# A change to a kernel

A Trainium2 kernel in raw Bass. Each change is traced through the code before it is run; then its result is given, and at the end why.

## The inputs

From the reference program:

~~~python
D_MODEL = 2048
BATCH = 1
SEQ = 256
DEPTH = 1
DEC_BATCH = 8
DEC_SEQ = 1
PAST_LEN = 2048
PAGE_SIZE = 128
N_MEM = 256
CHUNK = 128
GMLP_GROUPS = 6
GMLP_GROUP_DIM = 128
GMLP_WIDTH = GMLP_GROUPS * GMLP_GROUP_DIM
POOL_WINDOWS = (2, 4, 8, 16)
POOL_GROUPS = len(POOL_WINDOWS)
POOL_GROUP_DIM = 192
POOL_WIDTH = POOL_GROUPS * POOL_GROUP_DIM
POOL_STATE = max(POOL_WINDOWS) - 1
XA_HEADS = 4
XA_HEAD_DIM = 128
XA_WIDTH = XA_HEADS * XA_HEAD_DIM
N_BRANCHES = 3
IN_WIDTH = 2 * GMLP_WIDTH + POOL_WIDTH + XA_WIDTH + N_BRANCHES * D_MODEL
SPLITS = (GMLP_WIDTH, 2 * GMLP_WIDTH, 2 * GMLP_WIDTH + POOL_WIDTH,
          2 * GMLP_WIDTH + POOL_WIDTH + XA_WIDTH)
N_EXPERT_GROUPS = 4
EXPERTS_PER_GROUP = 8
N_EXPERTS = N_EXPERT_GROUPS * EXPERTS_PER_GROUP
TOP_K = 2
D_EXPERT = 512
EPS = 1e-6
kernel_name = "hybrid_gmlp_pool_memxattn_hmoe_step"
_drawn_inputs = setup_inputs
def setup_inputs(seed: int = 0) -> dict:
    key = jax.random.key(seed)
    ks = iter(jax.random.split(key, 48))
    f32 = jnp.float32
    def nrm(shape, scale):
        return jax.random.normal(next(ks), shape, f32) * scale
    def gain(shape):
        return 1.0 + 0.05 * jax.random.normal(next(ks), shape, f32)
    G, E = N_EXPERT_GROUPS, EXPERTS_PER_GROUP
    return {
        "x_prompt": nrm((BATCH, SEQ, D_MODEL), 1.0),
        "x_sample": nrm((DEC_BATCH, DEC_SEQ, D_MODEL), 1.0),
        "mem_prompt": nrm((BATCH, N_MEM, D_MODEL), 1.0),
        "cache_mem_k": nrm((DEPTH, DEC_BATCH, N_MEM, XA_HEADS, XA_HEAD_DIM), 1.0),
        "cache_mem_v": nrm((DEPTH, DEC_BATCH, N_MEM, XA_HEADS, XA_HEAD_DIM), 1.0),
        "state_pool": nrm((DEPTH, DEC_BATCH, POOL_STATE, POOL_WIDTH), 1.0),
        "g_mix": gain((DEPTH, D_MODEL)),
        "w_in": nrm((DEPTH, D_MODEL, IN_WIDTH), D_MODEL ** -0.5),
        "ln_v_g": gain((DEPTH, GMLP_WIDTH)),
        "ln_v_b": nrm((DEPTH, GMLP_WIDTH), 0.02),
        "w_s": nrm((DEPTH, GMLP_GROUPS, CHUNK, CHUNK), CHUNK ** -0.5),
        "b_s": gain((DEPTH, GMLP_GROUPS, CHUNK)),
        "w_pool": nrm((DEPTH, POOL_GROUPS, POOL_GROUP_DIM, POOL_GROUP_DIM), POOL_GROUP_DIM ** -0.5),
        "pool_scale": gain((DEPTH, POOL_WIDTH)),
        "g_mem": gain((DEPTH, D_MODEL)),
        "w_mkv": nrm((DEPTH, D_MODEL, 2 * XA_WIDTH), D_MODEL ** -0.5),
        "w_br_a": nrm((DEPTH, GMLP_WIDTH, D_MODEL), GMLP_WIDTH ** -0.5),
        "w_br_b": nrm((DEPTH, POOL_WIDTH, D_MODEL), POOL_WIDTH ** -0.5),
        "w_br_c": nrm((DEPTH, XA_WIDTH, D_MODEL), XA_WIDTH ** -0.5),
        "w_o": nrm((DEPTH, D_MODEL, D_MODEL), D_MODEL ** -0.5),
        "g_ffn": gain((DEPTH, D_MODEL)),
        "w_rg": nrm((DEPTH, D_MODEL, G), D_MODEL ** -0.5),
        "b_rg": nrm((DEPTH, G), 0.01),
        "w_re": nrm((DEPTH, G, D_MODEL, E), D_MODEL ** -0.5),
        "b_re": nrm((DEPTH, G, E), 0.01),
        "w_gate": nrm((DEPTH, G, E, D_MODEL, D_EXPERT), D_MODEL ** -0.5),
        "w_up": nrm((DEPTH, G, E, D_MODEL, D_EXPERT), D_MODEL ** -0.5),
        "w_down": nrm((DEPTH, G, E, D_EXPERT, D_MODEL), D_EXPERT ** -0.5),
        "g_final": gain((D_MODEL,)),
    }
def setup_inputs(seed=0):
    import zlib
    import numpy as np
    out = dict(_drawn_inputs(seed))
    spreads = {}
    factors = {'ln_v_b': 2.935, 'b_re': 8.39}
    for name, (base, spread) in spreads.items():
        noise = np.random.default_rng([zlib.crc32(name.encode()), seed]).standard_normal(out[name].shape)
        drawn = base * np.exp(spread * noise) if base else spread * noise
        out[name] = __import__('jax').numpy.asarray(drawn.astype(out[name].dtype))
    for name, factor in factors.items():
        out[name] = (out[name] * factor).astype(out[name].dtype)
    return out
~~~

## The kernel

This version passes the check below. Parts that the changes do not touch are left out, as marked.

~~~python
import concourse.bass as bass
from concourse import mybir
from contextlib import ExitStack
F32 = mybir.dt.float32
F32R = mybir.dt.float32r
I32 = mybir.dt.int32
ALU = mybir.AluOpType
ACT = mybir.ActivationFunctionType
AX = mybir.AxisListType
P = 128
D = 2048
KT = D // P
TP, TS = 256, 8
T = TP + TS
TILES = ((0, P), (P, P), (TP, TS))
NM = 256
NH, DH = 4, 128
GG = 6
BW = GG * P
PG = 192
WINDOWS = (2, 4, 8, 16)
NST = 15
PAD = 16
NG, NE = 4, 8
NX = NG * NE
DE = 512
EPS = 1e-6
SCALE = float(DH) ** -0.5
CAP = 32
EPR = 4
ROUNDS = NX // EPR
CHUNK = 4096
CC = CHUNK // KT
FAR = 10000.0
N_MKV, N_Z, N_GRP = 8, 22, 8
N_OUT = N_Z + 8 * N_GRP
N_UNIT = N_MKV + N_OUT + KT
PIECES = 2
Z_COLS = (768, 1024, 1280, 2304, 2560, 1536, 1792, 2048, 0, 256, 512)
GATE_COL = 2816
Z_V, Z_Q, Z_P, Z_U, Z_G = 8, 14, 18, 24, 30
Z_O = Z_G + 6 * N_GRP
Z_END = Z_O + 16
EARLY = (2, 3, 1, 9, 4)
CPR = 24
CREDIT = 8
PAIRS = CPR // 2
PAIR_SLOT = [4, 3, 0, 1, 2] * 2 + [0, 1]
HIGH_FIRST = (True, False, False, False, True)
SINGLES = 10
STAGED = 6
FIRST_PLACE = {c: c for c in range(6)} | {c: c - 1 for c in range(7, 11)} | {c: c - 11 for c in range(11, 21)} | {21: 4, 22: 5, 23: 6}
# ... lines 53 to 58 stand in the diff
    _n += count
    return _n - count
A_R = _span(1)
A_VR = _span(2)
A_RM = _span(1)
A_VN = _span(6)
A_SC, A_HO = [0] * NH, [0] * NH
A_SC[0] = _span(1)
A_SC[1] = _span(1)
A_SS = _span(1)
A_HO[0] = _span(1)
A_ST = _span(1)
A_SC[2] = _span(1)
A_HO[1] = _span(1)
A_SC[3] = _span(1)
A_SO = _span(1)
A_HO[2] = _span(1)
A_OT = _span(1)
A_HO[3] = _span(1)
A_MX = _span(5)
A_PL = _span(6)
A_O = _span(KT)
A_LT = _span(1)
A_POS = _span(1)
A_E = _n
AUX, TURN = 5, 4
JPR = 22
BR_PARTS = ((12, 16), (0, 6), (6, 12))
JOB_LATE, JOB_PW, JOB_H, JOB_NEXT, JOB_S = 8, 11, 12, 13, (14, 17, 20)
S0, G0 = 32, 64
ACC = ((0, P, 0, P), (0, P, P, P), (S0, S0 + TS, TP - S0, S0 + TS))
HRING = 4
LG = 36
POOL_IN = ((0, 1), (0, 1, 2), (1, 2), (3, 4), (3, 4, 5), (4, 5))
N_PB = sum(len(ks) for ks in POOL_IN)
def branch_kernel(nc, io, outs):
    (x_prompt, x_sample, x_cols, mem_prompt, mem_cols, k_cols, cache_v, state_cols, gain_cols, dense_units, ln_v_g, ln_v_b,
     w_s_cols, b_s, pool_blocks, router_cols, b_rg, b_re, expert_chunks, g_final) = io
    (y_prompt, y_sample, new_k, new_v, new_st_p, new_st_s, new_gv) = outs
    ctx = ExitStack()
    with ctx:
        def sb(name, n, dt=F32):
            return ctx.enter_context(nc.sbuf_tensor(name, [P, n], dt))
        def sem(name):
            return ctx.enter_context(nc.semaphore(name))
        arena = -(-nc.sbuf_base // 32) * 32
        ring = sb("ring", 4 * CHUNK + P)
        x_all = sb("x_all", 3 * D)
        trunk = sb("trunk", 3 * KT * T)
        side = sb("side", 17424 + CHUNK)
        ident = sb("ident", P)
        small = sb("small", 304)
        npass_i = sb("npass_i", 1, I32)
        bank = [ctx.enter_context(nc.psum_tensor(f"bank{i}", [P, 512], F32)) for i in range(8)]
        def view(t, at, *dims):
            n = 1
            for d in dims:
                n *= d
            v = t[:, at:at + n]
            if len(dims) == 1:
                return v
            names = "abc"[:len(dims)]
            pat = f"p ({' '.join(names)}) -> p {' '.join(names)}"
            return v.rearrange(pat, **dict(zip(names, dims)))
        x = view(x_all, 0, 3, D)
        brT = view(trunk, KT * T, KT, T)
        memT = view(trunk, 2 * KT * T, KT, NM)
        xT = view(x_all, 0, KT, T)
        x_rows = view(trunk, 0, 2, D)
        mem_rows = view(trunk, 2 * KT * T, 2, D)
        mem_squares = view(trunk, KT * T + 2 * BW, D)
# ... lines 130 to 133 left out
        at = 0
        xs_rows, squares = view(side, 0, D), view(side, D, D)
# ... lines 136 to 143 left out
        at = 4096
# ... lines 145 to 185 left out
        TRUNK0 = 4 * CHUNK + P + 3 * D
# ... lines 187 to 200 left out
        pair = [view(ring, 0, 2 * CHUNK), view(ring, UNIT0, 2 * CHUNK), view(trunk, 0, 2 * CHUNK),
                view(side, 4096, 2 * CHUNK), view(side, 12544, 2 * CHUNK)]
        def place(c):
            s = PAIR_SLOT[c // 2]
            return s, ((c % 2 == 1) != HIGH_FIRST[s]) * CHUNK
        stage = view(trunk, 2 * CHUNK, CHUNK)
        def words(c, n0, n1, first):
# ... lines 208 to 210 left out
            return pair[s][:, at + n0:at + n1]
# ... lines 212 to 214 left out
        hs, h = view(side, 2048, 512), view(side, 2048, 4, P)
        hT = view(side, 3072, 4, P)
        PwT = view(side, 3784, T)
        at = 2048
# ... lines 219 to 254 left out
        at = 12288
# ... lines 256 to 263 left out
        at = 12544 + 2 * CHUNK
# ... lines 265 to 274 left out
        acc2 = view(trunk, 2 * CHUNK, 2, D)
        xgT = view(side, 0, KT, P)
        P01 = trunk[:, CHUNK + 3 * D + KT * P:].rearrange("p (t e c) -> p t e c", t=3, e=EPR)
        P01f = view(trunk, CHUNK + 3 * D + KT * P, 3, P)
        g_row = x_all[G0:G0 + 1, 2 * D:3 * D]
        g_sb = view(side, 2 * P, 1536)
        hrow = x_all.rearrange("p (t j c) -> p t j c", t=3, j=KT)
        def acc(t, c0, c1):
            return acc2[:, t, c0:c1] if t < 2 else x[S0:S0 + TS, 2, c0:c1]
# ... lines 284 to 287 left out
        one_d, ss_part, slot_rms = view(small, 230, 1), view(small, 231, 3), view(small, 234, 1)
        ssm, ssx, ssh = view(small, 60, 2), view(small, 62, 3), view(small, 65, 3)
        ssk = view(small, 136, 3, KT)
        eps_col, ssf, ss_most = view(small, 244, 1), view(small, 245, 3), view(small, 248, 3)
        ssh4 = view(small, 259, 3, 4)
# ... lines 293 to 302 left out
        full = [sem(f"pair{i}_full") for i in range(5)]
        second_in, last_in = [sem(f"second{q}_in") for q in range(PAIRS - 1)], sem("last_in")
# ... lines 305 to 313 left out
        aux_ready, aux_done = sem("aux_ready"), sem("aux_done")
# ... lines 315 to 336 left out
        e_used, p_ready, p_step, silu_done, h_ready, y_ready = (
            sem("e_used"), sem("p_ready"), sem("p_step"), sem("silu_done"), sem("h_ready"), sem("y_ready"))
        sq_done, f_var, f_sqrt, f_rms = sem("sq_done"), sem("f_var"), sem("f_sqrt"), sem("f_rms")
# ... lines 340 to 349 left out
        def pair_fills(q):
            return sum(16 for k in range(q + 1) if PAIR_SLOT[k] == PAIR_SLOT[q])
        def round_fills(q):
            return sum(16 for k in range(PAIRS) if PAIR_SLOT[k] == PAIR_SLOT[q])
        units_v = dense_units.rearrange("m p n -> p m n")
        chunk_v = expert_chunks.rearrange("r c p n -> p c r n")
        pair_v = expert_chunks.rearrange("r (q t) p n -> r q (t p n)", t=2).rearrange("r q (p m) -> p q r m", p=P)
# ... lines 357 to 361 left out
        def _(sp):
# ... lines 363 to 440 left out
            with sp.Fori(0, N_GRP - 1) as g:
                for u in range(2, 10):
                    sp.wait_ge(*lo_after(N_Z + u - 2, g))
                    if u == 6:
                        sp.sem_inc(sp_step, 1)
                    unit_load(sp, bass.ds(g * 8 + (N_MKV + N_Z + u), 1), u % 2)
            def residual(k):
                sp.dma_start(hcol[:, k % HRING:k % HRING + 2, :], x_cols[:, k:k + 2, :]).then_inc(xcol_in[k // 2 % 2], 16)
            def words_of(c, n0, n1, round_of, signal, first=False):
                at = place(c)[1]
                src = chunk_v[:, c, round_of, n0:n1] if c // 2 == PAIRS - 1 else pair_v[:, c // 2, round_of, at + n0:at + n1]
                sp.dma_start(words(c, n0, n1, first).rearrange("p (o n) -> p o n", o=1), src).then_inc(signal, 16)
            def one_load(c, round_of, first=False):
                words_of(c, 0, CHUNK, round_of, second_in[c // 2] if c % 2 else full[PAIR_SLOT[c // 2]], first)
            def first_load(c):
                if c % 2 == 0 and pair_fills(c // 2) > 16:
                    sp.wait_ge(full[PAIR_SLOT[c // 2]], pair_fills(c // 2) - 16)
                if c < CPR - 1:
# ... lines 459 to 462 left out
            def pair_load(q, round_of):
                s = PAIR_SLOT[q]
                if q < PAIRS - 1:
                    sp.sem_inc(second_in[q], 16)
                    sp.dma_start(pair[s].rearrange("p (o n) -> p o n", o=1), pair_v[:, q, round_of, :]).then_inc(full[s], 16)
                else:
                    one_load(2 * q, round_of)
                    words_of(2 * q + 1, 0, CHUNK // 2, round_of, last_in)
                    words_of(2 * q + 1, CHUNK // 2, CHUNK, round_of, half_full)
            for n in range(N_OUT - 6, N_OUT + 16):
                next_unit(N_MKV + n)
                if n == N_OUT - 6:
                    sp.wait_ge(aux_done, A_PL + 6)
                    sp.dma_start(wr, router_cols).then_inc(router_in, 16)
                    sp.dma_start(lgb[:, 0:NG], row(b_rg[0], P)).then_inc(router_in, 16)
                    sp.dma_start(lgb[:, NG:36], row(b_re[0].rearrange("g e -> (g e)"), P)).then_inc(router_in, 16)
                    first_load(0)
                if n == N_OUT - 4:
                    residual(0)
                    residual(2)
                if n >= N_OUT:
                    k = n - N_OUT
                    if k == 3:
                        sp.wait_ge(merged, 2 + 2 * N_GRP)
                    if k >= 6 and k % 2 == 0:
                        sp.wait_ge(aux_ready, A_O + k - 4)
                        sp.wait_ge(lg_ready, k // 2 - 2)
                        residual(k - 2)
                    if k == 2:
                        sp.wait_ge(x_zero, 1)
                        sp.dma_start(g_row, g_final.rearrange("(o n) -> o n", o=1)).then_inc(gfin_in, 16)
                    if 3 <= k < 3 + 2 * len(EARLY) and k % 2:
                        first_load(EARLY[k // 2 - 1])
            sp.wait_ge(aux_ready, A_O + KT - 4)
            sp.wait_ge(lg_ready, KT // 2 - 2)
            residual(KT - 2)
            for half, signal in ((0, half0_full), (1, second_in[2])):
                sp.wait_ge(*lo_after(N_OUT + 14 + half))
                words_of(5, half * (CHUNK // 2), (half + 1) * (CHUNK // 2), slice(0, 1), signal, True)
            sp.wait_ge(z_ready, Z_END - 1)
            first_load(7)
            sp.wait_ge(z_ready, Z_END)
            for c in (STAGED, 8, 10):
                first_load(c)
            sp.wait_ge(rows_last, 1)
            sp.dma_start(x[S0:S0 + TS, 2, :], x[0:TS, 2, :]).then_inc(acc2_in, 16)
            sp.wait_ge(np_ready, 1)
            npass = sp.value_load(npass_i[0:1, 0:1], min_val=1, max_val=9)
            def pair_after(q, p, base, of_round):
                if p is not None:
                    sp.wait_ge(e_used, base + (p + 1))
                pair_load(q, of_round)
            def ones_after(q, p, base, of_round):
                for i in range(2):
                    if p is not None:
                        sp.wait_ge(e_used, base + (p + i))
                    one_load(2 * q + i, of_round)
            def first_after(c, p):
                sp.wait_ge(e_used, CREDIT + (p + 1))
                first_load(c)
            for c in range(11, 21):
                first_after(c, c - 11 if c < 17 else c - 10)
            for c in (21, 22, 23):
                first_after(c, c - 6)
            for q, p in ((0, 12), (1, 14), (4, 20), (2, 22), (3, 23)):
                pair_after(q, p, CREDIT, slice(1, 2))
            with sp.Fori(0, npass) as k:
# ... lines 530 to 538 stand in the diff
                for q in range(LAST_PAIR + 1, PAIRS - 1):
                    ones_after(q, FREED_BY[q], last, slice(ROUNDS - 1, ROUNDS))
                pair_after(11, FREED_BY[11], last, slice(ROUNDS - 1, ROUNDS))
                with sp.If(k < npass - 1):
                    for q in range(5):
                        ones_after(q, AHEAD[q], last, slice(0, 1))
                    base = (k + 1) * (ROUNDS * CPR) + CREDIT
                    for q in range(5, 10):
                        ones_after(q, FREED_BY[q], base, slice(0, 1))
                    pair_after(10, FREED_BY[10], base, slice(0, 1))
                    for q in (0, 1):
                        pair_after(q, AHEAD[q], base, slice(1, 2))
                    pair_after(11, FREED_BY[11], base, slice(0, 1))
                    for q in (2, 3, 4):
                        pair_after(q, AHEAD[q], base, slice(1, 2))
                sp.nop()
            for i in range(4):
                t, cols = i // 2, slice(i % 2 * 1024, (i % 2 + 1) * 1024)
                sp.wait_ge(y_final, i + 1)
                if i == 3:
                    sp.wait_ge(ya_final, 1)
                sp.dma_start(y_prompt[0, t * P:(t + 1) * P, cols], acc2[:, t, cols]).then_inc(y_out, 16)
            sp.wait_ge(y_final, 5)
            sp.wait_ge(ya_final, 2)
            sp.dma_start(y_sample[:, 0, :], acc(2, 0, D)).then_inc(y_out, 16)
            sp.wait_ge(y_out, 80)
        @block.gpsimd
        def _(pool):
            nc.gpsimd.memset(ident[:, :], 0.0).then_inc(pool_chain, 1)
            pool.wait_ge(pool_chain, 1)
            nc.gpsimd.affine_select(out=ident[:, :], in_=ident[:, :], compare_op=ALU.not_equal, fill=1.0, base=0,
                                    pattern=[[-1, P]], channel_multiplier=1).then_inc(id_ok, 1)
            nc.gpsimd.memset(ones_0, 1.0).then_inc(ones_ok, 1)
            nc.gpsimd.memset(spread_g, 0.0).then_inc(spread_ok, 1)
            pool.wait_ge(spread_ok, 1)
            nc.gpsimd.memset(spread_g[G0:G0 + 1, :], 1.0).then_inc(spread_ok, 1)
            pool.wait_ge(spread_ok, 2)
            pool.wait_ge(z_ready, N_MKV)
            nc.gpsimd.memset(ppad_flat, 0.0).then_inc(zero_ok, 1)
            nc.gpsimd.memset(qpad_flat, 0.0).then_inc(zero_ok, 1)
            nc.gpsimd.iota(rc, pattern=[[0, 4], [1, 16]], base=1, channel_multiplier=0,
                           allow_small_or_imprecise_dtypes=True).then_inc(rc_ok, 1)
            pool.wait_ge(const_in, 32)
            nc.gpsimd.affine_select(out=wsT, in_=wsT, compare_op=ALU.is_ge, fill=0.0, base=0,
                                    pattern=[[0, GG], [1, P]], channel_multiplier=-1).then_inc(wsT_ok, 1)
            pool.wait_ge(aux_ready, A_SO + 1)
            nc.gpsimd.memset(x[:, 2, :], 0.0).then_inc(x_zero, 1)
            pool.wait_ge(router_in, 48)
            nc.gpsimd.tensor_tensor(wr, wr, gffnr.unsqueeze(2).to_broadcast([P, KT, 36]), ALU.mult).then_inc(wr_ok, 1)
            pool.wait_ge(br_ready, 2 * N_GRP)
            pool.wait_ge(merged, 2 + 2 * N_GRP)
            nc.gpsimd.memset(lgT, 0.0).then_inc(lt_ok, 1)
            nc.gpsimd.tensor_tensor(fold, ident[:, 0:LG], ident[:, 64:64 + LG], ALU.add).then_inc(lt_ok, 1)
            nc.gpsimd.memset(shift[0:TS, 0:S0], 0.0).then_inc(shift_ok, 1)
            nc.gpsimd.tensor_copy(shift[0:TS, S0:S0 + TS], ident[0:TS, 0:TS]).then_inc(shift_ok, 1)
            nc.gpsimd.memset(comb, 0.0).then_inc(tri_ok, 1)
            nc.gpsimd.memset(sel4, 0.0).then_inc(tri_ok, 1)
            nc.gpsimd.iota(cut2, pattern=[[1, NE]], base=2 - (NE - 1), channel_multiplier=0,
                           allow_small_or_imprecise_dtypes=True).then_inc(tri_ok, 1)
            nc.gpsimd.iota(cut1, pattern=[[1, NE]], base=1 - (NE - 1), channel_multiplier=0,
                           allow_small_or_imprecise_dtypes=True).then_inc(tri_ok, 1)
            nc.gpsimd.iota(cidx, pattern=[[1, CAP]], base=0, channel_multiplier=0,
                           allow_small_or_imprecise_dtypes=True).then_inc(tri_ok, 1)
            nc.gpsimd.iota(rev, pattern=[[-1, NE]], base=NE, channel_multiplier=0,
                           allow_small_or_imprecise_dtypes=True).then_inc(tri_ok, 1)
            nc.gpsimd.iota(thr, pattern=[[CAP, 9]], base=0, channel_multiplier=0,
                           allow_small_or_imprecise_dtypes=True).then_inc(tri_ok, 1)
# ... lines 606 to 609 left out
            nc.gpsimd.memset(PwT, 0.0).then_inc(y_ready, 1)
# ... lines 611 to 614 left out
        def _(act):
# ... lines 616 to 624 left out
            def hi_piece(b, p):
                js = slice(p * KT // PIECES, (p + 1) * KT // PIECES)
                nc.scalar.activation(w_hi[b][:, js, :], raw[b][:, js, :], ACT.Copy).then_inc(hi_done, 1)
# ... lines 628 to 634 left out
            def mem_high(q):
                act.wait_ge(mem_in[q], 16)
                for j in range(4 * q, 4 * q + 4):
                    nc.scalar.activation(mem_hi[:, j, :], memT[:, j, :], ACT.Copy, scale=gmemc[:, j:j + 1]).then_inc(mem_hi_done, 1)
            def take_kv(n):
                next_hi(n)
                if n < NH:
                    nc.scalar.activation(kT[:, n, :], take_z(n)[:, 0:NM], ACT.Copy).then_inc(z_done, 1)
                else:
                    act.sem_inc(z_done, 1)
            def row_sums(rows, n, i, out=squares):
                link(nc.scalar.activation(out[0:n, :], rows, ACT.Square, accum_out=ss_all[0:n, i:i + 1]))
            def xn_high(q):
                act.wait_ge(xn_done, q + 1)
                js = slice(4 * q, 4 * q + 4)
                nc.scalar.activation(xn_hi[:, js, :], xT[:, js, :], ACT.Copy).then_inc(xn_hi_done, 1)
            act.wait_ge(ss_zero, 3)
            nc.scalar.activation(small[:, 228:229], eps_col, ACT.Sqrt)
# ... lines 653 to 671 left out
            nc.scalar.activation(rx, ssx, ACT.Sqrt, scale=1.0 / D, bias=eps_col).then_inc(x_sqrt, 1)
# ... lines 673 to 682 left out
            def row_squares(k):
                act.wait_ge(aux_ready, A_O + k + 1)
                ps = bank[2 + (A_O + k + TURN) % AUX]
                for t, (_, n) in enumerate(TILES):
                    nc.scalar.activation(sq_rows[0:n, t, :], ps[0:n, t * P:(t + 1) * P], ACT.Square, scale=D ** -0.5,
                                         accum_out=ssk[0:n, t, k:k + 1]).then_inc(sq_blk, 1)
            def exp_head(hd):
# ... lines 690 to 693 left out
                for t in range(2):
                    ins = nc.scalar.activation(Pp[hd % 2][t],
                                               ps[:, t * NM:(t + 1) * NM], ACT.Exp, bias=negm[:, hd, t:t + 1],
                                               scale=SCALE, accum_out=rs[:, hd, t:t + 1])
# ... lines 698 to 700 left out
            def exp_sample():
                act.wait_ge(negm_ready, 3)
                nc.scalar.activation(Ps, bank[2 + (A_SS + TURN) % AUX][:, 0:NM], ACT.Exp, bias=snegm,
                                     scale=SCALE, accum_out=srs).then_inc(exp_done, 1)
            def probs_columns(hd):
# ... lines 706 to 708 left out
                nc.scalar.activation(PpT_flat[hd % 2], bank[7][:, :], ACT.Copy).then_inc(ht_done, 1)
# ... lines 710 to 712 left out
            def take_q(n):
                next_hi(n)
                nc.scalar.activation(qT[:, n - Z_Q, :], take_z(n)[:, 0:T], ACT.Copy).then_inc(z_done, 1)
            def take_p(n):
                next_hi(n)
                nc.scalar.activation(pT[:, n - Z_P, PAD:PAD + T], take_z(n)[:, 0:T], ACT.Copy).then_inc(z_done, 1)
# ... lines 719 to 730 left out
            nc.scalar.activation(rm, ssm, ACT.Sqrt, scale=1.0 / D, bias=eps_col).then_inc(mem_sqrt, 1)
# ... lines 732 to 736 left out
            exp_head(0)
            exp_head(1)
            take_p(Z_P + 1)
            exp_sample()
            take_p(Z_P + 2)
            probs_columns(0)
            take_p(Z_P + 3)
            probs_columns(1)
            exp_head(2)
            take_p(Z_P + 4)
            exp_head(3)
            act.wait_ge(ln_var, 1)
            nc.scalar.activation(lvar, lvar, ACT.Sqrt).then_inc(ln_sqrt, 1)
            take_p(Z_P + 5)
            probs_columns(2)
            take_u(Z_U)
            probs_columns(3)
            for n in range(Z_U + 1, Z_G):
                take_u(n)
            act.wait_ge(aux_done, A_MX + 5)
            act.wait_ge(gv_out, 16)
            def gate_unit(g, u):
                used = (z_ready, g * 6 + (Z_G + u + 1)) if u < 6 else (br_ready, g * 2 + (u - 5))
                split_hi(u % 2, raw_count(N_Z + u + 2, g), used)
                if u < 2:
                    act.wait_ge(merged, g * 2 + (u + 1))
                if u < 6:
                    nc.scalar.activation(sg[:, u % 2, u // 2, :], bank[u % 2][:, 0:T], ACT.Sigmoid).then_inc(z_done, 1)
            def branch_high(i):
                j0, j1 = BR_PARTS[i]
                nc.scalar.activation(br_hi[:, j0:j1, :], brT[:, j0:j1, :], ACT.Copy).then_inc(br_hi_done, 1)
            for u in range(8):
                gate_unit(0, u)
                if u == 1:
                    act.wait_ge(aux_done, A_PL + 6)
                    act.wait_ge(kv_out, 48)
                    act.wait_ge(st_out, 32)
                if 1 <= u < 4:
                    branch_high(u - 1)
            with act.Fori(1, N_GRP) as g:
                for u in range(8):
                    gate_unit(g, u)
            nc.scalar.activation(rm, rm, ACT.Sqrt)
            for k in range(KT):
                if k + 2 < KT:
                    split_hi(k % 2, raw_count(N_OUT + k + 2), (z_ready, Z_O + k + 1))
                if k < KT - 1:
                    row_squares(k)
            act.wait_ge(lg_ready, KT // 2)
            act.wait_ge(lt_ok, 1)
            nc.scalar.activation(lgT[64:64 + LG, :], bank[7][64:64 + LG, 0:T], ACT.Copy).then_inc(lgt_ready, 1)
            act.wait_ge(h_var, 1)
            nc.scalar.activation(rh, ssh, ACT.Sqrt, bias=eps_col).then_inc(h_sqrt, 1)
            act.wait_ge(aux_ready, A_O + KT)
            ps = bank[2 + (A_O + KT - 1 + TURN) % AUX]
            act.wait_ge(x_zero, 1)
            nc.scalar.activation(x[0:TS, 2, D - P:D], ps[0:TS, 2 * P:3 * P], ACT.Copy)
            nc.scalar.activation(x[:, 0:2, D - P:D], ps[:, 0:2 * P].rearrange("p (t c) -> p t c", t=2),
                                 ACT.Copy).then_inc(rows_last, 1)
            act.wait_ge(lg_exp_in, 1)
            nc.scalar.activation(r4[0], r4[0], ACT.Exp).then_inc(lg_exp, 1)
            act.wait_ge(z_ready, Z_END)
            act.wait_ge(lg_exp_in, 2)
            nc.scalar.activation(r1[5], r1[5], ACT.Exp).then_inc(lg_exp, 1)
            act.wait_ge(e_used, CREDIT + STAGED + 1)
            for t in range(2):
# ... lines 803 to 828 stand in the diff
                nc.scalar.activation(y[p0:p1, 0, :], bank[2 + t][p0:p1, :], ACT.Square, scale=D ** -0.5,
                                     accum_out=ssf[p0:p1, t:t + 1]).then_inc(fin_sq, 1)
                act.wait_ge(fin_sq, t + 1)
                nc.scalar.activation(rx[p0:p1, t:t + 1], ssf[p0:p1, t:t + 1], ACT.Sqrt,
                                     bias=ss_most[p0:p1, t:t + 1]).then_inc(f_sqrt, 1)
            act.wait_ge(f_rms, 2)
            nc.scalar.activation(acc2[:, 1, 1024:1536], acc2[:, 1, 1024:1536], ACT.Copy, scale=rx[:, 1:2]).then_inc(ya_final, 1)
            act.wait_ge(f_rms, 3)
            nc.scalar.activation(acc(2, 0, 1536), acc(2, 0, 1536), ACT.Copy, scale=rx[S0:S0 + TS, 2:3]).then_inc(ya_final, 1)
        @block.vector
        def _(dve):
            chain = [0]
            def link(ins):
                chain[0] += 1
                ins.then_inc(dve_chain, 1)
                dve.wait_ge(dve_chain, chain[0])
            def take(job):
                dve.wait_ge(aux_ready, job + 1)
                return bank[2 + (job + TURN) % AUX]
            V = nc.vector
            nc.vector.memset(small[:, 60:68], 1.0).then_inc(ss_zero, 1)
            V.memset(pT[:, :, 0:PAD], 0.0).then_inc(pad_ok, 1)
            V.memset(small[:, 259:271], 1.0).then_inc(ss_zero, 1)
            V.memset(one_d, 1.0 / D).then_inc(pad_ok, 1)
            V.memset(eps_col, EPS).then_inc(ss_zero, 1)
            V.memset(small[:, 288:296], 1.0).then_inc(sq_done, 1)
            V.memset(rx, 1.0).then_inc(merged, 2)
            V.memset(rm, 1.0).then_inc(e_used, CREDIT)
            def split_lo(n, g=0, pieces=range(PIECES)):
                for p in pieces:
                    js = slice(p * KT // PIECES, (p + 1) * KT // PIECES)
                    dve.wait_ge(hi_done, g * (8 * PIECES) + (PIECES * (N_MKV + n) + p + 1))
                    V.tensor_tensor(w_lo[n % 2][:, js, :], raw[n % 2][:, js, :], w_hi[n % 2][:, js, :],
                                    ALU.subtract).then_inc(lo_done, 1)
            def mem_low(q):
                for j in range(4 * q, 4 * q + 4):
                    dve.wait_ge(mem_hi_done, j + 1)
                    V.scalar_tensor_tensor(out=mem_lo[:, j, :], in0=memT[:, j, :], scalar=gmemc[:, j:j + 1],
                                           in1=mem_hi[:, j, :], op0=ALU.mult, op1=ALU.subtract).then_inc(mem_ready, 1)
            def root_diag(root, i0, i1):
                link(V.reciprocal(r_all[:, i0:i1], r_all[:, i0:i1]))
                dve.wait_ge(id_ok, 1)
                for i in range(i0, i1):
                    V.tensor_scalar(diag[:, i, :], ident[:, :], r_all[:, i:i + 1], None, ALU.mult).then_inc(dg0_ready, 1)
            def xn_scale(q):
                ps = take(A_R)
                for j in range(4 * q, 4 * q + 4):
                    ins = V.scalar_tensor_tensor(out=xT[:, j, :], in0=xT[:, j, :], scalar=gmixc[:, j:j + 1],
                                                 in1=ps[:, 0:T], op0=ALU.mult, op1=ALU.mult)
                    if j == KT - 1:
                        ins.then_inc(aux_done, 1)
                        dve.wait_ge(aux_done, A_R + 1)
                        ins = dve.nop()
                ins.then_inc(xn_done, 1)
            def xn_low(q):
                dve.wait_ge(xn_hi_done, q + 1)
                js = slice(4 * q, 4 * q + 4)
                V.tensor_tensor(xn_lo[:, js, :], xT[:, js, :], xn_hi[:, js, :], ALU.subtract).then_inc(xn_ready, 1)
            split_lo(-8, pieces=(0,))
            dve.wait_ge(gcol_in, 16)
            mem_low(0)
            mem_low(1)
            split_lo(-8, pieces=(1,))
            mem_low(2)
            mem_low(3)
            split_lo(-7)
# ... lines 895 to 931 left out
            for t, (_, n) in enumerate(TILES):
# ... lines 933 to 939 left out
            def ln_stats(t):
# ... lines 941 to 946 left out
                link(V.tensor_tensor_reduce(out=ln_sq[0:n, :], in0=v, in1=v, scale=1.0, scalar=0.0,
                                            op0=ALU.mult, op1=ALU.add, accum_out=lvar[0:n, t:t + 1]))
# ... lines 949 to 1016 left out
            def pool_group(g, src, other):
# ... lines 1018 to 1026 left out
                for k, p0, p1 in pieces:
                    V.scalar_tensor_tensor(out=diff[p0:p1, k, PAD:TP], in0=src[p0:p1, k, 2 * PAD:PAD + TP], scalar=1.0 / w,
                                           in1=pT[p0:p1, k, 2 * PAD:PAD + TP], op0=ALU.mult, op1=ALU.subtract)
                    link(V.tensor_tensor(tmp16[p0:p1, :], src[p0:p1, k, PAD:2 * PAD], rc[p0:p1, g, :], ALU.mult))
                    link(V.tensor_tensor(diff[p0:p1, k, 0:PAD], tmp16[p0:p1, :], pT[p0:p1, k, PAD:2 * PAD], ALU.subtract))
                    link(V.tensor_reduce(wsum[p0:p1, :], ext[p0:p1, k, :, PAD - w:PAD], AX.X, ALU.add))
                    link(V.scalar_tensor_tensor(out=diff[p0:p1, k, TP:T], in0=wsum[p0:p1, :], scalar=1.0 / w,
                                                in1=pT[p0:p1, k, PAD + TP:PAD + T], op0=ALU.mult, op1=ALU.subtract))
# ... lines 1035 to 1045 left out
            for g, w in enumerate(WINDOWS):
# ... lines 1047 to 1082 left out
            def merge(g, b):
# ... lines 1084 to 1095 left out
                cols = bass.ds(g * (2 * T) + b * T, T)
# ... lines 1097 to 1107 left out
            with dve.Fori(1, N_GRP) as g:
# ... lines 1109 to 1170 left out
            for p1, t0, t1 in ((P, 0, 2), (TS, 2, 3)):
                n = t1 - t0
                hot = ohg[0:p1, t0:t1].unsqueeze(3).to_broadcast([p1, n, NG, NE])
                V.tensor_tensor(sel[0:p1, t0:t1], hot, t8[0:p1, t0:t1].unsqueeze(2).to_broadcast([p1, n, NG, NE]),
# ... lines 1175 to 1201 left out
            def take_gather(q, base, job):
                dve.wait_ge(aux_ready, base + (A_E + job + 1))
                V.tensor_tensor(xgT[:, 2 * q:2 * q + 2, :], bank[7 - job % 2][:, 0:2 * P].rearrange("p (j t) -> p j t", j=2),
                                gffnr[:, 2 * q:2 * q + 2].unsqueeze(2).to_broadcast([P, 2, P]), ALU.mult).then_inc(aux_done, 1)
            for jj, (b, signal, count, done) in enumerate(((7, first_turned, 1, first_taken), (5, aux_ready, A_E + 1, aux_done))):
# ... lines 1207 to 1219 left out
            for p1, t0, t1 in ((P, 0, 2), (TS, 2, 3)):
                n = t1 - t0
                hot = ohg[0:p1, t0:t1].unsqueeze(3).to_broadcast([p1, n, NG, NE])
                V.tensor_tensor(comb[0:p1, t0:t1], hot, esel[0:p1, t0:t1].unsqueeze(2).to_broadcast([p1, n, NG, NE]),
# ... lines 1224 to 1229 left out
            with dve.Fori(0, npass) as k:
                with dve.Fori(0, ROUNDS) as r:
                    it = k * ROUNDS + r
                    def add(n, job):
                        for t, (p0, p1, _, _) in enumerate(ACC):
                            dve.wait_ge(aux_ready, it * JPR + (A_E + job + t + 1))
                            xv = acc(t, n * 512, (n + 1) * 512)
                            V.tensor_tensor(xv, xv, bank[7 - (job + t) % 2][p0:p1, :], ALU.add).then_inc(aux_done, 1)
                    for q in range(1, 8):
# ... lines 1239 to 1241 left out
                        dve.wait_ge(aux_ready, it * JPR + (A_E + q + 1))
                        if q == 7:
                            V.tensor_copy(slot_rms, bank[6][:, 2 * P:2 * P + 1])
# ... lines 1245 to 1248 left out
                    for t, (p0, p1, _, _) in enumerate(ACC):
                        dve.wait_ge(aux_ready, it * JPR + (A_E + JOB_LATE + t + 1))
                        V.tensor_copy(acc(t, 3 * 512, D), bank[2 + t][p0:p1, :]).then_inc(aux_done, 1)
                    dve.wait_ge(aux_ready, it * JPR + (A_E + JOB_PW + 1))
                    V.tensor_copy(PwT, bank[7 - JOB_PW % 2][:, 0:T]).then_inc(aux_done, 1)
                    slot_hot(bass.ds(r * EPR + EPR, EPR), it + 2)
                    slot_weights(bass.ds(r * EPR + EPR, EPR))
# ... lines 1256 to 1258 left out
                    dve.wait_ge(silu_done, it + 1)
                    dve.wait_ge(e_used, it * CPR + (CREDIT + 16))
                    V.scalar_tensor_tensor(out=h.rearrange("s j p -> s (j p)"), in0=bank[1][:, :], scalar=slot_rms, in1=hs,
                                           op0=ALU.mult, op1=ALU.mult).then_inc(h_ready, 1)
                    dve.wait_ge(aux_ready, it * JPR + (A_E + JOB_H + 1))
                    V.tensor_copy(hT.rearrange("p j s -> p (j s)"), bank[7 - JOB_H % 2][:, :]).then_inc(aux_done, 1)
                    take_gather(0, it * JPR, JOB_NEXT)
                    dve.wait_ge(sq_done, it * 9 + 1)
                    add(0, JOB_S[0])
                    add(1, JOB_S[1])
                    add(2, JOB_S[2])
                V.tensor_scalar(cidx, cidx, float(CAP), None, ALU.add).then_inc(cidx_step, 1)
                dve.wait_ge(cidx_step, k + 1)
            dve.wait_ge(sq_done, npass * (9 * ROUNDS) + 1)
            link(V.tensor_reduce(ss_most, ssh4[:, :, 0:3], AX.X, ALU.add))
            V.tensor_scalar(ss_most, ss_most, EPS, None, ALU.add).then_inc(f_var, 1)
            for t, (p0, p1, _, _) in enumerate(ACC):
                V.tensor_tensor(acc(t, 0, 1024), acc(t, 0, 1024), g_sb[p0:p1, 0:1024], ALU.mult)
            dve.wait_ge(g_ready, npass * (4 * ROUNDS))
            for t, (p0, p1, _, _) in enumerate(ACC):
                link(V.tensor_tensor(acc(t, 1024, 1536), acc(t, 1024, 1536), bank[0][p0:p1, :], ALU.mult))
            def root(t):
                p0, p1, _, _ = ACC[t]
                dve.wait_ge(f_sqrt, t + 1)
                V.reciprocal(rx[p0:p1, t:t + 1], rx[p0:p1, t:t + 1]).then_inc(f_rms, 1)
                dve.wait_ge(f_rms, t + 1)
            def scale(t, c0, c1):
                return V.tensor_scalar(acc(t, c0, c1), acc(t, c0, c1), rx[:, t:t + 1], None, ALU.mult)
            def scale_last(t):
                p0, p1, _, _ = ACC[t]
                return V.scalar_tensor_tensor(out=acc(t, 1536, D), in0=bank[2 + t][p0:p1, :], scalar=rx[p0:p1, t:t + 1],
                                              in1=g_sb[p0:p1, 1024:1536], op0=ALU.mult, op1=ALU.mult)
            root(0)
            scale(0, 0, 1024).then_inc(y_final, 1)
            scale(0, 1024, 1536)
            scale_last(0).then_inc(y_final, 1)
            root(1)
            scale(1, 0, 1024).then_inc(y_final, 1)
# ... lines 1297 to 1300 left out
        def _(pe):
# ... lines 1302 to 1398 left out
            for t, (t0, cnt) in enumerate(TILES):
# ... lines 1400 to 1459 left out
            def pooled():
# ... lines 1461 to 1463 left out
                for k, ks in enumerate(POOL_IN):
# ... lines 1465 to 1472 left out
            def branches(g):
                pe.wait_ge(br_split, 3)
                for b in range(2):
                    pe.wait_ge(merged, g * 2 + (b + 1))
                    for i, (k0, k1) in enumerate(((0, 6), (6, 12), (12, 16))):
# ... lines 1478 to 1485 left out
            with pe.Fori(1, N_GRP) as g:
# ... lines 1487 to 1490 left out
            def out_rows(k):
                ps = aux(A_O + k)
                pe.wait_ge(z_done, Z_O + k + 1)
                for t, (t0, cnt) in enumerate(TILES):
# ... lines 1495 to 1517 left out
            def stay_busy(n, b=1):
                for _ in range(n):
# ... lines 1520 to 1532 left out
            for t, (t0, cnt) in enumerate(TILES):
# ... lines 1534 to 1537 left out
            for t in range(2):
                if t == 0:
                    pe.wait_ge(aux_done, A_O + KT - 1)
                mm(bank[2 + t][:, :], ident[:, :], x[:, t, 3 * 512:D], start=True, stop=True)
            pe.wait_ge(shift_ok, 2)
            mm(bank[4][0:S0 + TS, :], shift[0:TS, :], x[0:TS, 2, 3 * 512:D], start=True, stop=True)
# ... lines 1544 to 1553 left out
            def gather(q, base, job):
                pe.wait_ge(aux_done, base + (A_E + job - 1))
# ... lines 1556 to 1573 left out
            for jj, (b, signal) in enumerate(((7, first_turned), (5, aux_ready))):
# ... lines 1575 to 1584 left out
            def expert_round(it, first):
                def eaux(q):
                    pe.wait_ge(aux_done, it * JPR + (A_E + q - 1))
                    return bank[7 - q % 2]
                def scatter_late():
                    pe.wait_ge(y_ready, it * 4 + 1)
# ... lines 1591 to 1593 left out
                    for t, (_, _, t0, cnt) in enumerate(ACC):
                        mm(bank[2 + t][0:cnt, :], PwT[:, t0:t0 + cnt], y[:, 1, :], start=False,
                           stop=True).then_inc(aux_ready, 1)
                def last_columns(t):
                    cnt = ACC[t][3]
                    rows = acc2[:, t, 3 * 512:D] if t < 2 else x[:, 2, 3 * 512:D]
# ... lines 1600 to 1602 left out
                def scatter(n):
                    for t, (_, _, t0, cnt) in enumerate(ACC):
                        ps = eaux(JOB_S[n] + t)
                        if t == 0:
                            pe.wait_ge(y_ready, it * 4 + (n + 2))
                        mm(ps[0:cnt, :], PwT[:, t0:t0 + cnt], y[:, n % 2, :], start=True, stop=True).then_inc(aux_ready, 1)
                for c in range(CPR):
                    if 1 <= c < 8:
                        pe.wait_ge(aux_done, it * JPR + (A_E + c))
# ... lines 1612 to 1618 left out
                    if c == 8:
                        ps = eaux(JOB_PW)
                        pe.wait_ge(p_ready, it + 1)
                        for t, (t0, cnt) in enumerate(TILES):
                            ins = tr(ps[:, t0:t0 + cnt], Pwf[0:cnt, t, :], ident[0:cnt, 0:cnt])
                        ins.then_inc(aux_ready, 1)
                    if c == 0:
                        pe.wait_ge(aux_done, it * JPR + (A_E + JOB_NEXT + 1 - JPR))
                    elif c < 8:
                        pe.wait_ge(even_taken, it * 7 + c)
                    if c == 17:
                        pe.wait_ge(p_step, it + 2)
                        gather(0, it * JPR, JOB_NEXT)
                    if c in (18, 20, 22):
                        scatter((c - 18) // 2)
                    if c == 19:
                        pe.wait_ge(aux_done, it * JPR + (A_E + JOB_LATE + 3))
                        last_columns(0)
                    if c == 14:
                        pe.wait_ge(aux_done, it * JPR + (A_E + JOB_PW + 1))
# ... lines 1639 to 1647 left out
                    if c == 16:
# ... lines 1649 to 1653 left out
                        pe.wait_ge(aux_done, it * JPR + (A_E + JOB_H + 1))
                    if c % 2 == 0:
                        pe.wait_ge(full[PAIR_SLOT[c // 2]], it * round_fills(c // 2) + pair_fills(c // 2))
                    elif c < CPR - 1:
                        pe.wait_ge(second_in[c // 2], it * 16 + 16)
                    elif c == CPR - 1:
                        pe.wait_ge(last_in, it * 16 + 16)
                    for jj in range(2):
                        w = weights(c, jj, first)
                        if jj and c < 8:
                            pe.wait_ge(aux_done, it * JPR + (A_E + c + 1))
                        if jj and c == CPR - 1:
# ... lines 1666 to 1676 left out
                    ins.then_inc(e_used, 1)
            expert_round(0, True)
            with pe.Fori(1, npass * ROUNDS) as it:
                expert_round(it, False)
            pe.wait_ge(y_ready, npass * (4 * ROUNDS) + 1)
            for t, (_, _, t0, cnt) in enumerate(ACC):
# ... lines 1683 to 1688 left out
def pack_experts(w_gate, w_up, w_down):
    import numpy as np
    out = np.empty((ROUNDS, CPR, P, CHUNK), np.float32)
    into = out.reshape(ROUNDS, CPR, P, 2, EPR, DE)
    for i, w in enumerate((w_gate, w_up)):
        w = np.asarray(w).reshape(ROUNDS, EPR, KT // 2, 2, P, DE)
        into[:, 8 * i:8 * i + 8] = w.transpose(0, 2, 4, 3, 1, 5)
    w = np.asarray(w_down).reshape(ROUNDS, EPR, 2, 2, P, 4, 512)
    into[:, 16:].reshape(ROUNDS, 4, 2, P, 2, EPR, 512)[:] = w.transpose(0, 5, 2, 4, 3, 1, 6)
    for q in range(PAIRS - 1):
        order = slice(None, None, -1) if HIGH_FIRST[PAIR_SLOT[q]] else slice(None)
        both = out[:, 2 * q:2 * q + 2][:, order].transpose(0, 2, 1, 3)
        out[:, 2 * q:2 * q + 2] = np.ascontiguousarray(both).reshape(ROUNDS, 2, P, CHUNK)
    return out
def columns(*rows):
    import numpy as np
    x = np.concatenate([np.asarray(r).reshape(-1, D) for r in rows])
    return np.ascontiguousarray(x.reshape(-1, KT, P).transpose(2, 1, 0))
def pack_units(w_mkv, w_in, w_br_a, w_br_b, w_br_c, w_o):
# ... lines 1708 to 1720 left out
    for g in range(N_GRP):
        for u in range(8):
            c0 = g * CC + u % 2 * P
            put(N_MKV + N_Z + 8 * g + u, branches[:, c0:c0 + P] if u >= 6 else
                win[:, GATE_COL + u // 2 * D + c0:GATE_COL + u // 2 * D + c0 + P])
# ... lines 1726 to 1737 left out
def pool_blocks(w_pool):
    import numpy as np
    full = np.zeros((BW, BW), np.float32)
    for g in range(4):
        full[g * PG:(g + 1) * PG, g * PG:(g + 1) * PG] = np.asarray(w_pool)[0, g]
    blocks = [full[kb * P:(kb + 1) * P, k * P:(k + 1) * P] for k, ks in enumerate(POOL_IN) for kb in ks]
# ... lines 1744 to 1750 left out
def router_columns(w_rg, w_re):
    import numpy as np
    both = np.concatenate([np.asarray(w_rg)[0], np.asarray(w_re)[0].transpose(1, 0, 2).reshape(D, NX)], axis=1)
    return np.ascontiguousarray(both.reshape(KT, P, NG + NX).transpose(1, 0, 2))
def kernel(**inputs):
# ... lines 1756 to 1774 left out
    for i, shape in enumerate(_OUTS):
# ... lines 1776 to 1778 left out
    res = [_np.asarray(r.results[0][f"out_{i}"]).reshape(shape) for i, shape in enumerate(_OUTS)]
# ... lines 1780 to 1783 left out
~~~

## The check

Each version is built for the chip and then run in the instruction-level simulator with its race detector on. The run must end, and the outputs must be finite and agree with the reference within bounds. A version can fail by a data race, a semaphore race, a deadlock, NaN or inf, wrong values, a read of memory that it has not written, or a refusal by the build. The simulator fills memory that was never written with NaN and refuses most reads of bytes that still belong to an earlier tile.

## Change 1, to the kernel above

~~~diff
--- before.py
+++ after.py
@@ -53,6 +53,7 @@
 FREED_BY = {5: 1, 6: 3, 7: 5, 8: 7, 9: 9, 10: 15, 11: 17}
 AHEAD = {0: None, 1: None, 2: 21, 3: 23, 4: None}
 LAST_PAIR = 7
+BY_ACT = (8, 2, 3)
 _n = 0
 def _span(count):
     global _n
@@ -530,9 +531,11 @@
                 with sp.Fori(1, ROUNDS - 1) as r:
                     at = k * (ROUNDS * CPR) + r * CPR + CREDIT
                     for q in range(5, PAIRS):
-                        pair_after(q, FREED_BY[q], at, bass.ds(r, 1))
+                        if q not in BY_ACT:
+                            pair_after(q, FREED_BY[q], at, bass.ds(r, 1))
                     for q in range(5):
-                        pair_after(q, AHEAD[q], at, bass.ds(r + 1, 1))
+                        if q not in BY_ACT:
+                            pair_after(q, 19 if q == 4 else None, at, bass.ds(r + 1, 1))
                 last = k * (ROUNDS * CPR) + ((ROUNDS - 1) * CPR + CREDIT)
                 for q in range(5, LAST_PAIR + 1):
                     pair_after(q, FREED_BY[q], last, slice(ROUNDS - 1, ROUNDS))
@@ -803,26 +806,37 @@
                 nc.scalar.activation(acc2[:, t, :], x[:, t, :], ACT.Copy).then_inc(acc_ready, 1)
             act.wait_ge(np_ready, 1)
             npass = act.value_load(npass_i[0:1, 0:1], min_val=1, max_val=9)
+            def pair_by_act(q, round_of):
+                s = PAIR_SLOT[q]
+                act.sem_inc(second_in[q], 16)
+                act.dma_start(pair[s].rearrange("p (o n) -> p o n", o=1), pair_v[:, q, round_of, :]).then_inc(full[s], 16)
+            def act_round(it, this=None, next=None):
+                act.wait_ge(e_used, it * CPR + (CREDIT + 8))
+                if this is not None:
+                    pair_by_act(8, this)
+                nc.scalar.activation(hs, bank[0][:, :], ACT.Silu, scale=slot_rms).then_inc(silu_done, 1)
+                for n in range(4):
+                    act.wait_ge(e_used, it * CPR + (CREDIT + 18 + 2 * n))
+                    if n:
+                        act.wait_ge(sq_done, it * 9 + (3 * n + 1))
+                    nc.scalar.activation(y[:, n % 2, :], bank[2 + n][:, :], ACT.Copy).then_inc(y_ready, 1)
+                    if n >= 2 and next is not None:
+                        pair_by_act(n, next)
+                    if n == 0:
+                        nc.scalar.activation(ssf[:, 2:3], eps_col, ACT.Sqrt)
+                    for t, (p0, p1, _, _) in enumerate(ACC):
+                        if n == 3:
+                            break
+                        q = 3 * n + t
+                        act.wait_ge(aux_done, it * JPR + (A_E + JOB_S[n] + t + 1))
+                        act.wait_ge(sq_done, it * 9 + (q + 1))
+                        nc.scalar.activation(y[p0:p1, 1 - n % 2, :], acc(t, n * 512, (n + 1) * 512), ACT.Square,
+                                             scale=D ** -0.5, accum_out=ssh4[p0:p1, t, n:n + 1]).then_inc(sq_done, 1)
             with act.Fori(0, npass) as k:
-                with act.Fori(0, ROUNDS) as r:
-                    it = k * ROUNDS + r
-                    act.wait_ge(e_used, it * CPR + (CREDIT + 8))
-                    nc.scalar.activation(hs, bank[0][:, :], ACT.Silu, scale=slot_rms).then_inc(silu_done, 1)
-                    for n in range(4):
-                        act.wait_ge(e_used, it * CPR + (CREDIT + 18 + 2 * n))
-                        if n:
-                            act.wait_ge(sq_done, it * 9 + (3 * n + 1))
-                        nc.scalar.activation(y[:, n % 2, :], bank[2 + n][:, :], ACT.Copy).then_inc(y_ready, 1)
-                        if n == 0:
-                            nc.scalar.activation(ssf[:, 2:3], eps_col, ACT.Sqrt)
-                        for t, (p0, p1, _, _) in enumerate(ACC):
-                            if n == 3:
-                                break
-                            q = 3 * n + t
-                            act.wait_ge(aux_done, it * JPR + (A_E + JOB_S[n] + t + 1))
-                            act.wait_ge(sq_done, it * 9 + (q + 1))
-                            nc.scalar.activation(y[p0:p1, 1 - n % 2, :], acc(t, n * 512, (n + 1) * 512), ACT.Square,
-                                                 scale=D ** -0.5, accum_out=ssh4[p0:p1, t, n:n + 1]).then_inc(sq_done, 1)
+                act_round(k * ROUNDS)
+                with act.Fori(1, ROUNDS - 1) as r:
+                    act_round(k * ROUNDS + r, bass.ds(r, 1), bass.ds(r + 1, 1))
+                act_round(k * ROUNDS + (ROUNDS - 1))
             act.wait_ge(f_var, 1)
             for t, (p0, p1, _, _) in enumerate(ACC):
                 act.wait_ge(fin_ready, t + 1)
~~~

### Trace

1. Hunks in order.
- Hunk 1 adds `BY_ACT = (8, 2, 3)`.
- Hunk 2 drops pairs 8, 2 and 3 from the SP loop over rounds 1 to 6. It also replaces the `AHEAD` argument of the look-ahead pairs: pair 4 gets 19, pairs 0 and 1 get `None`.
- Hunk 3 adds `pair_by_act` (`second_in[q]` +16, then a DMA into `pair[s]` with `full[s]` +16). It moves the ACT round body into `act_round`, and splits the eight rounds into round 0, a loop over 1 to 6, and round 7. Touched are ring slots 0 and 1, `second_in[8]`, `second_in[2]`, `second_in[3]`, `full[0]`, `full[1]`. Banks 0 and 2 to 5 are read as before.

2. Slot map. `PAIR_SLOT` is 4, 3, 0, 1, 2, 4, 3, 0, 1, 2, 0, 1. Slot 0 holds pairs 2, 7, 10; slot 1 holds 3, 8, 11; slot 2 holds 4, 9; slot 3 holds 1, 6; slot 4 holds 0, 5. Pair q carries chunks 2q and 2q+1. So ACT fills slot 1 with pair 8 after chunks 6, 7, slot 0 with pair 2 after chunks 20, 21, and slot 1 with pair 3 after chunks 22, 23.

3. Coverage of rounds: does any pair load twice or never?
- Round 0 comes from `first_load` (chunk 5 from two direct `words_of` calls) in the first pass and from the `sp.If` block in later ones.
- Pairs 0 to 4 of round 1 come from the SP lines with `slice(1, 2)`, before the loop or in the `sp.If`.
- `act_round(k * ROUNDS + r, bass.ds(r, 1), bass.ds(r + 1, 1))` runs r = 1 to 6: pair 8 of rounds 1 to 6, pairs 2 and 3 of rounds 2 to 7.
- Pair 8 of round 7 is in `range(LAST_PAIR + 1, PAIRS - 1)` = 8, 9, 10 on SP.
- Rounds 0 and 7 on ACT have `None` and load nothing.
Each pair is loaded once per round.

4. Does ACT overwrite weights still being read? For pair 8 the gate is `act.wait_ge(e_used, it * CPR + (CREDIT + 8))`. At round 1 that is 24 + 8 + 8 = 40. `rm`'s memset gives 8 and round 0 gives 24, so 40 means chunks 0 to 7 of round 1 are done. SP formerly waited `at + (7 + 1)`, also 40. For n = 2 the gate is `CREDIT + 18 + 4` = +22, so chunks 20 and 21 are done; for n = 3 it is +24, chunks 22 and 23. At r = 6 the values are 160, 174 and 176. `e_used` rises on the last matmul of a chunk, and the Trainium skill states matmuls start and complete in program order, so all reads of the slot are over. The DMA follows the wait in ACT's own stream; it need not wait for the intervening ACTIVATE, which touches `y` and a bank, not the ring.

5. Now SP's changed waits. Order in the loop is now 5, 6, 7, 9, 10, 11, 0, 1, 4. Thresholds for the first six are +2, +4, +6, +10, +16, +18, rising. Pair 0 has no wait of its own: slot 4 needs chunk 11 done (+12), and +18 covers it. Pair 1: slot 3 needs chunk 13 (+14), covered too. Pair 4 formerly leaned on the +22 and +24 waits of pairs 2 and 3, which have left SP. Is its slot 2 still guarded? Pair 9 is chunks 18 and 19, needing +20; `19 if q == 4` gives `at + 20`. It is guarded exactly.

6. After the SP loop, the round 7 code keeps its own waits. Pairs 5, 6, 7 wait last+2, +4, +6; the ones of 8 wait +8 for the second chunk and +7 for the first. Chunk 16 goes into slot 1's low half (`HIGH_FIRST[1]` False), freed by chunk 6 in that same half. In the `sp.If`, pairs 2 and 3 still use `AHEAD` 21 and 23 with waits, so pair 4 there still follows +24. This closes.

7. Two engines now increment `full[1]` and `full[0]`: can one increment satisfy a wait meant for another? Slot 1, round r: PE waits 48r + 16 for pair 3, 48r + 32 for pair 8, 48r + 48 for pair 11. Pair 8's DMA is issued only after `e_used` +8, which PE raises after having passed the pair 3 wait. Pair 11 on SP is issued after +18, past the pair 8 wait at chunk 16. Pair 3 for r+1 is issued after +24, past the pair 11 wait at chunk 22. Slot 0 runs the same way: pair 7 after +6 (pair 2 met), pair 10 after +16 (pair 7 met), pair 2 after +22 (pair 10 met). So one DMA at a time is in flight per `full` semaphore, which answers the skill's warning about two in-flight DMAs sharing one. At the hand-over in round 7, SP's chunk 16 load follows last+7, after the PE wait on ACT's pair 3 load at chunk 6.

8. `second_in`: the sem_inc of 16 comes before the DMA lands, so does PE read the odd chunk early? The odd chunk follows the even chunk of the same pair, whose wait on `full` covers the whole 2 × 4096 words. The count: `second_in[8]` is 16 after round 0 (SP), 32 after round 1 (ACT, at +8); PE waits `it * 16 + 16` = 32 at chunk 17 of round 1. The increment for r follows PE's chunk 17 wait of r − 1. `second_in[2]` and `[3]` rise at +22 and +24, past PE's chunk 5 and chunk 7 waits. In round 7, SP's chunk 17 increment follows last+8, hence ACT's last one. Ordered.

9. Deadlock: pair 2 is issued after the n = 2 copy. ACT reaches it after the n = 1 squares, needing `aux_done` from `add(1, ...)`, whose scatter PE issues at c = 20. None of that needs the next round's pairs. Pair 3 follows the n = 3 copy, gated by `e_used` +24 and `sq_done` 10. The n = 2 squares depend on scatter(2) at c = 22 with `y_ready` `it * 4 + 4`, given by the n = 2 copy before them. PE's next round may wait for pair 2 at chunk 4 and pair 3 at chunk 6, while ACT needs nothing of that round. Pair 8 precedes Silu and blocks nothing. Does SP stall behind ACT? SP waits only on `e_used`, so no cycle appears.

10. The moved ACT body: all waits (`e_used`, `sq_done`, `aux_done`) and counts are kept with `it` = 8k, 8k + r, 8k + 7. `ssf` and `y` accesses keep their order. The DMA comes from ACT, an HWDGE issuer per the skill; shape [128, 1, 8192] fp32 matches the SP form, with 128 partitions giving k = 16. `act.sem_inc` is already in use on ACT; the register range in `bass.ds(r + 1, 1)` reaches 7 at most, inside `ROUNDS` = 8.

11. Weighing: every printed gate is as strong as the one it replaces. The riskiest new access is ACT's pair 3 DMA into slot 1 while pair 11 could be in use; `act.wait_ge(e_used, it * CPR + (CREDIT + 18 + 2 * n))` with n = 3 closes it. Whether the builder has room for the extra ACT registers is not shown. The forecast is that the version passes.

Verdict before the run: it passes the check (chance of passing: 90 in 100).

### Result

The version passed the check. It also gave the right result on a Trainium2 chip.

## Why change 1 passed

A near version failed with a data race:

~~~text
RaceCondition: Single-core race (core 0)
WRITE(trunk) without proper synchronization with prior op WRITE(trunk) that updates pair2_full to 64, but this WRITE only waited on pair2_full >= 48. Both are SDMA packets (numbered per (queue, engine) ring, over the whole run, in the order their producers registered them): prior is packets on HWDGE queue of SP (qSPDynamicHW) engines 0,1,2,3,4,5,6,7,8,9,10,11,12,13,14,15 (#196 on engine 0); current is packets on HWDGE queue of SP (qSPDynamicHW) engines 0,1,2,3,4,5,6,7,8,9,10,11,12,13,14,15 (#203 on engine 0): same ring (engine 0), but no packet from #196 up to (not including) #203 carries DMB  [cut]
[cut]
~~~

From that version to this one:

~~~diff
--- before.py
+++ after.py
@@ -536,5 +536,5 @@
                     for q in range(5):
                         if q not in BY_ACT:
-                            pair_after(q, AHEAD[q], at, bass.ds(r + 1, 1))
+                            pair_after(q, 19 if q == 4 else None, at, bass.ds(r + 1, 1))
                 last = k * (ROUNDS * CPR) + ((ROUNDS - 1) * CPR + CREDIT)
                 for q in range(5, LAST_PAIR + 1):
~~~

The easiest place to break was pair 4's look-ahead load into slot 2, which is `view(trunk, 0, 2 * CHUNK)`. Pair 9 (chunks 18 and 19) uses the same slot.

Before the change, `AHEAD[4]` was `None`. Pair 4 was safe because pairs 2 and 3 came just ahead of it on SP with waits at +22 and +24. `if q not in BY_ACT` takes those waits off SP, so the last one left is pair 11's +18. That count proves only that chunks 0 to 17 are used.

The line that holds is `pair_after(q, 19 if q == 4 else None, at, bass.ds(r + 1, 1))`. It waits for `at + 20`, when chunk 19 is done. PE reaches chunk 18 only after its `full` wait for pair 9, so both that load and its reads are over.

The near version differs in this line alone, passing `AHEAD[q]`. Its message fits: slot 2 gains 32 per round, so 48 is likely pair 4 of round 1 and 64 pair 9 of round 1. The write that waited only for 48 is then pair 4 of round 2. The message finds no barrier between the packets, and the Trainium skill's page on DMA says that sharing an engine and queue does not order two DMAs. The near version on a chip: not run.

The moved loads keep gates of +8, +22 and +24.

The trace in hindsight. The forecast was right. Step 5 decided it: it saw that pair 4 had leaned on the +22 and +24 waits of pairs 2 and 3, and that `19 if q == 4` gives `at + 20`, just what chunks 18 and 19 need. The near version's message confirms that point.

No step here misjudges a gate's sufficiency, but "as strong as the one it replaces" in step 11 is too broad: pair 4 in effect followed +24 before and follows +20 now, which is weaker and still enough.

Step 11 named ACT's pair 3 load as the riskiest access; the near run points to pair 4, which step 5 had closed. Step 4 rests partly on left-out lines, since the instruction behind `ins.then_inc(e_used, 1)` is not printed. The pass settles the doubt about the builder's room for the extra ACT registers.

To carry over. When some loads move from one issuing queue to another, list the waits that leave with them, and check each later load on the old queue that has no wait of its own against the last wait still ahead of it.
